# A change to a kernel

A Trainium2 kernel in Tile for eight cores. Each change is traced through the code before it is run; then its result is given, and at the end why.

## The inputs

From the reference program:

~~~python
D_MODEL = 2048
BATCH = 1
SEQ = 256
DEPTH = 1
CHUNK = 64
Q_BLOCK = 128
MIX_WIDTH = D_MODEL
DIFF_HEADS = 4
DIFF_QK_DIM = 128
DIFF_V_DIM = 2 * DIFF_QK_DIM
DIFF_WIDTH = DIFF_HEADS * DIFF_V_DIM
GMLP_CHUNK = 128
GMLP_GROUPS = 8
GMLP_GROUP_DIM = 128
GMLP_WIDTH = GMLP_GROUPS * GMLP_GROUP_DIM
IN_DIM = 3 * DIFF_HEADS * 2 * DIFF_QK_DIM // 2 * 2 // 2 * 1 + 0
IN_DIM = 2 * (DIFF_HEADS * 2 * DIFF_QK_DIM) + DIFF_WIDTH + 2 * GMLP_WIDTH
NUM_BUCKETS = 32
MAX_DISTANCE = 128
FFN_HIDDEN = ((8 * D_MODEL // 3 + 255) // 256) * 256
PLE_DIM = 256
EPS = 1e-6
NEG_INF = -1e30
N_META = 16
POOL_WIDTH = D_MODEL
POOL_WINDOWS = (2, 4, 8, 16)
N_POOL_GROUPS = len(POOL_WINDOWS)
POOL_GROUP = POOL_WIDTH // N_POOL_GROUPS
CONV_WIDTH = D_MODEL
CONV_K = 3
N_BRANCHES = 2
FFN_HIDDEN_2 = ((8 * D_MODEL // 3 + 255) // 256) * 256
IN_PROJ_WIDTH = POOL_WIDTH + 3 * CONV_WIDTH + N_BRANCHES * D_MODEL
_drawn_inputs = setup_float32
def setup_float32(seed=0):
    out = dict(first_inputs(seed))
    for name, value in second_inputs(seed + 1).items():
        if name != "x":
            out[name + "_2"] = value
    return out
def setup_float32(seed=0):
    import zlib
    import numpy as np
    out = dict(_drawn_inputs(seed))
    spreads = {}
    factors = {'lambda_k1': 2.957,
     'lambda_q2': 2.884,
     'gmlp_ln_b': 7.168,
     'norm_mix_g_2': 2.977,
     'b_gate_2': 8.0,
     'pool_scale_2': 30.933,
     'norm_ffn_g_2': 14.984,
     'norm_final_g_2': 7.719}
    for name, (base, spread) in spreads.items():
        noise = np.random.default_rng([zlib.crc32(name.encode()), seed]).standard_normal(out[name].shape)
        drawn = base * np.exp(spread * noise) if base else spread * noise
        out[name] = __import__('jax').numpy.asarray(drawn.astype(out[name].dtype))
    for name, factor in factors.items():
        out[name] = (out[name] * factor).astype(out[name].dtype)
    return out
def setup_inputs():
    return {k: jnp.asarray(v).astype(jnp.bfloat16) for k, v in setup_float32(0).items()}
~~~

## The kernel

This version passes the check below. Parts that the changes do not touch are left out, as marked.

~~~python
import heapq
import numpy as np
import concourse.bass as bass
import concourse.tile as tile
from concourse import mybir
BF = mybir.dt.bfloat16
F32 = mybir.dt.float32
I32 = mybir.dt.int32
ALU = mybir.AluOpType
ACT = mybir.ActivationFunctionType
AX = mybir.AxisListType
GROUPS = [list(range(8))]
EPS = 1e-6
SCALE = 128 ** -0.5
NEG = -1e30
D = 2048
HID = 704
SLOT = 3072
W8 = ("core_a", "core_b", "hbm")
def input_shard_spec():
    return {
        "w_out": (None, None, W8),
# ... lines 23 to 39 left out
def _bucket_onehot():
    first = [0, 1, 2, 3, 4, 5, 6, 7, 8, 12, 16, 23, 32, 46, 64, 91]
    table = np.zeros((32, 384), np.float32)
    for i in range(383):
        delta = i - 255
        n = abs(delta)
        b = max(k for k in range(16) if n >= first[k])
        table[b + (16 if delta > 0 else 0), i] = 1.0
    return table
def _core_table():
    t = np.zeros((8, 128, 8), np.float32)
    for r in range(8):
        g = r // 2
        t[r, :, 0] = 1.0 if r < 4 else 0.0
        t[r, :, 1] = 0.0 if r < 4 else 1.0
        t[r, :, 2] = 1.0 if g >= 1 else 0.0
        t[r, :, 3] = 1.0 if g >= 2 else 0.0
        t[r, :, 4] = 1.0 if g >= 3 else 0.0
        t[r, :, 5] = 1.0 / (2, 4, 8, 16)[g]
        t[r, :, 6] = 0.8 if r < 4 else 0.0
    return t
V_LAM = 0
V_SUB = 4
V_FFN = 8
V_MIX = 16
V_FFN2 = 18
V_PSC = 20
V_FG = 22
V_CW = 24
V_BGA = 30
V_BGB = 32
def kernel(tc: tile.TileContext, ins: dict, outs: list) -> None:
    nc = tc.nc
    V, S, P, T, G = nc.vector, nc.scalar, nc.gpsimd, nc.tensor, nc.sync
    out = outs[0]
    from contextlib import ExitStack
    with ExitStack() as stack:
        cp = stack.enter_context(tc.tile_pool(name="const", bufs=1))
        wp = stack.enter_context(tc.tile_pool(name="wts", bufs=18))
        evp = stack.enter_context(tc.tile_pool(name="ev", bufs=4))
        sp = stack.enter_context(tc.tile_pool(name="act", bufs=2))
        tp = stack.enter_context(tc.tile_pool(name="tmp", bufs=2))
        pm = stack.enter_context(tc.tile_pool(name="pm", bufs=6, space=bass.MemoryType.PSUM))
        ps = stack.enter_context(tc.tile_pool(name="ps", bufs=2, space=bass.MemoryType.PSUM))
        dp = stack.enter_context(tc.tile_pool(name="dram", bufs=1, space=bass.MemoryType.DRAM))
# ... lines 85 to 99 left out
        def wdma(dst, src):
            i = G.dma_start(out=dst, in_=src)
            if hold[0] is not None:
                tc.add_manual_dep(
# ... lines 104 to 110 left out
            if len(wdmas) >= w:
                tc.add_manual_dep(
# ... lines 113 to 125 left out
        def run_due():
            if clk[2]:
                return
            clk[2] = True
            while due and due[0][0] <= clk[0]:
                resume(heapq.heappop(due)[2])
            clk[2] = False
        def cmm(o, w_, x_, **kw):
            T.matmul(o, w_, x_, **kw)
            if not idle[0]:
                n = 1
                for d in x_.shape[1:]:
                    n *= d
                clk[0] += max(n / 1950.0, 0.16)
        def resume(g):
            try:
                d = next(g)
            except StopIteration:
                return
            clk[3] += 1
            heapq.heappush(due, (clk[0] + d, clk[3], g))
        dv = [0.0]
        def use(c):
            dv[0] = max(dv[0], clk[0]) + c
            return dv[0] - clk[0]
        def spawn(g):
            clk[3] += 1
            heapq.heappush(due, (clk[0], clk[3], g))
            run_due()
        def flush():
            clk[0] += clk[1]
            clk[1] = 0.0
            run_due()
# ... lines 159 to 171 left out
        def until(t):
            flush()
            idle[0] = True
            while due and due[0][0] <= t:
                clk[0] = max(clk[0], due[0][0])
                run_due()
            idle[0] = False
            clk[0] = max(clk[0], t)
        def mm(o, w_, x_, **kw):
            lastmm[0] = T.matmul(o, w_, x_, **kw)
            n = 1
            for d in x_.shape[1:]:
                n *= d
            clk[1] += n / 1950.0
            if not clk[2] and clk[1] > 0.35:
                flush()
        def slot():
            return wp.tile([128, SLOT], BF, name="w", tag="w")
# ... lines 190 to 195 left out
        ones_w = cp.tile([128, 256], BF, name="ones_w")
        V.memset(ones_w[:], 1.0)
        def warm(n):
            p_ = ps.tile([128, 256], F32, name="wup", tag="ps")
            for _ in range(n):
                T.matmul(p_[:, :], ones_w[:, 0:128], ones_w[:], start=True, stop=True)
# ... lines 202 to 205 left out
        identf = cp.tile([128, 128], F32, name="identf")
        S.dma_start(out=identf[:], in_=ident_d[:, :])
        g1r = cp.tile([16, 128], BF, name="g1r")
# ... lines 209 to 213 left out
        vecA = cp.tile([16, 128], BF, name="vecA")
        vecB = cp.tile([64, 128], BF, name="vecB")
        V.memset(vecA[:], 0.0)
        V.memset(vecB[:], 0.0)
        def pdma(after=None, **kw):
            i = P.dma_start(**kw)
            if after is not None:
                tc.add_manual_dep(
                    i.ins,
                    wdmas[after].ins.name,
                    mybir.DependencyInfo(mybir.DependencyClass.Sync, mybir.DependencyReason.DATA),
                    reason="stream order",
                )
        def vload(t, row, n, src, after=None):
            pdma(after, out=t[row : row + n, :], in_=src.rearrange("(n c) -> n c", c=128))
        rbc = cp.tile([32, 1], BF, name="rbc")
# ... lines 230 to 257 left out
        ctab = cp.tile([128, 8], F32, name="ctab")
# ... lines 259 to 277 left out
        gbs = cp.tile([1, 256], BF, name="gbs")
# ... lines 279 to 283 left out
        negr = cp.tile([1, 128], BF, name="negr")
        V.memset(negr[:], 0.0)
        V.memset(negr[:, 0:64], NEG)
        ones_b = cp.tile([128, 1], BF, name="ones_b")
        V.memset(ones_b[:], 1.0)
        ones_f = cp.tile([128, 128], F32, name="ones_f")
        V.memset(ones_f[:], 1.0)
        identb = cp.tile([128, 128], BF, name="identb")
        V.tensor_copy(identb[:], identf[:])
        def rsq(dst, v, parts=128):
            y = tp.tile([128, 2], F32, name="rsq_y")
            m = tp.tile([128, 2], F32, name="rsq_m")
            y0, y1 = y[:parts, 0:1], y[:parts, 1:2]
            m0, m1 = m[:parts, 0:1], m[:parts, 1:2]
            V.tensor_scalar(y0.bitcast(I32), v.bitcast(I32), -0.5, float(0x5F3759DF), op0=ALU.mult, op1=ALU.add)
            yield 0.2
            V.scalar_tensor_tensor(m0, v, y0, y0, op0=ALU.mult, op1=ALU.mult)
            yield 0.25
            V.scalar_tensor_tensor(y1, m0, 3.0, y0, op0=ALU.subtract, op1=ALU.mult)
            yield 0.2
            V.scalar_tensor_tensor(m1, v, y1, y1, op0=ALU.mult, op1=ALU.mult)
            yield 0.25
            V.scalar_tensor_tensor(dst, m1, 12.0, y1, op0=ALU.subtract, op1=ALU.mult)
            yield 0.2
        RD = D ** 0.5 / 16.0
        pg = ps.tile([128, 16], BF, name="pg", tag="ps")
        T.transpose(pg[:, :], g1r[:, :], identb[:16, :16])
        g1 = cp.tile([128, 16], F32, name="g1")
        V.tensor_copy(g1[:], pg[:, :])
        rxc, rxb, xdg = [None, None], [None, None], [None, None]
        def x_chain(h):
            sx = tp.tile([128, 2], F32, name="sx")
            sq = tp.tile([128, 2048], BF, name="sqx", tag="sq", bufs=1)
# ... lines 317 to 319 left out
            v = tp.tile([128, 1], F32, name="vx")
            V.scalar_tensor_tensor(v[:], sx[:, 0:1], D * EPS, sx[:, 1:2], op0=ALU.add, op1=ALU.add)
            r0 = tp.tile([128, 1], F32, name="r0")
            yield 0.2
            yield from rsq(r0[:], v[:])
            r = cp.tile([128, 1], F32, name=f"rxc{h}")
            V.tensor_scalar(r[:], r0[:], RD, None, op0=ALU.mult)
            rxc[h] = r
            dg = tp.tile([128, 128], F32, name="dg", bufs=2)
            V.tensor_scalar(dg[:], identf[:], r[:, 0:1], None, op0=ALU.mult)
            xdg[h] = dg
        def x_spread(h):
            p_ = ps.tile([128, 128], F32, name="prb", tag="ps")
            T.matmul(p_[:, :], ones_f[:], xdg[h][:], start=True, stop=True)
            rb = cp.tile([128, 128], F32, name=f"rxb{h}")
            V.tensor_copy(rb[:], p_[:, :])
            rxb[h] = rb
            done.add(("x", h))
        def x_transpose(h):
            for q in range(4):
                if q < 2:
                    pt = ps.tile([128, 4, 128], BF, name="pt", tag="ps")
                else:
                    pt = pm.tile([128, 4, 128], BF, name="ptm", tag="pm")
# ... lines 344 to 356 left out
        pq = [pm.tile([128, 4, 128], F32, name="pq", tag="pm") for h in range(2)]
        pv_ = [pm.tile([128, 256], F32, name="pvn", tag="pm") for h in range(2)]
# ... lines 359 to 378 left out
        bdram = dp.tile([128 * 384], BF, name="bdram")
        bias = cp.tile([128, 256], BF, name="bias")
        vtA = cp.tile([128, 16], F32, name="vtA")
        neglam = cp.tile([128, 1], F32, name="lam")
        sub = cp.tile([128, 2], F32, name="sub")
        wst = cp.tile([128, 2, 128], BF, name="wst")
        hT = [cp.tile([128, 2, 128], F32, name=f"hT{h}") for h in range(2)]
        lnbm = early[:, 2304:2560]
        lngm = cp.tile([128, 256], BF, name="lngm")
        gbm = cp.tile([1, 256], BF, name="gbm")
        def bias_chain():
            V.tensor_copy(rbb, rbc[:, 0:1].to_broadcast([32, 128]))
            yield 1.3
            pb = pm.tile([128, 384], F32, name="pb", tag="pm")
# ... lines 393 to 402 left out
        def vecs_chain():
            pvA = ps.tile([128, 16], BF, name="pvA", tag="ps")
            T.transpose(pvA[:, :], vecA[:, :], identb[:16, :16])
            V.tensor_copy(vtA[:], pvA[:, :])
            prod = tp.tile([128, 2], F32, name="prod", bufs=1)
# ... lines 408 to 411 left out
            pl = ps.tile([128, 2], F32, name="pl", tag="ps")
            T.matmul(pl[:, :], ones_f[:], prod[:], start=True, stop=True)
            el = tp.tile([128, 2], F32, name="el", bufs=1)
# ... lines 415 to 419 left out
        def gmlp_setup_chain():
            pt = ps.tile([128, 2, 128], BF, name="pt", tag="ps")
            for j in range(2):
                T.transpose(pt[:, j, :], wsn[:, j, :], identb[:])
            V.tensor_copy(wst[:], pt[:, :, :])
            V.memset(wst[64:128, :, 0:64], 0.0)
            V.tensor_scalar(lngm[:], lngB, ctab[:, 1:2], 1.0 / 16.0, op0=ALU.mult, op1=ALU.mult)
            V.tensor_scalar(lnbm, lnb, ctab[:, 1:2], None, op0=ALU.mult)
            V.tensor_scalar(gbm[:], gbs[:], ctab[0:1, 1:2], None, op0=ALU.mult)
            yield 0.0
        turns = [0, 0]
        def turn(h):
            turns[h] += 1
            return f"s{h}{turns[h] % 2}"
        def gather(dst, src, h, stream=None):
            with tc.collective(
                replica_groups=GROUPS, shared_outs=[dst], sems=1, stream=stream or turn(h)
            ) as cc:
                inc = cc.remote_dma_broadcast_einops(
                    dst, src, remote_sem=cc.sems[0], repeat="R p f -> S p R f"
                )
                cc.wait_inc(cc.sems[0], inc, acquire=[dst])
        def all2all(dst, src, h):
            with tc.collective(
                replica_groups=GROUPS, shared_outs=[dst], sems=1, stream=turn(h)
            ) as cc:
                inc = cc.remote_dma_broadcast_einops(
                    dst, src, remote_sem=cc.sems[0], rearrange="R p S f -> S p R f"
                )
                cc.wait_inc(cc.sems[0], inc, acquire=[dst])
        EVW = 292
        def ev_tile(w):
            t = evp.tile([128, 8, EVW], BF, name="ev", tag="ev")
            return t[:, :, :].rearrange("p a b -> p (a b)")[:, : 8 * w].rearrange("p (a b) -> p a b", a=8)
        def kview(ev, w=128):
            return ev[:, :, : 2 * w].rearrange("p r (j t) -> p r j t", j=2)
        def put_ss(src, col, hx):
            sq = tp.tile([128, 2, 128], BF, name="sqh")
            S.activation(sq[:], hx[:, :, :], ACT.Square)
            def rest(eps=D * EPS / 8):
                p_ = ps.tile([128, 1], F32, name="pss", tag="ps")
                for j in range(2):
                    T.matmul(p_[:, :], sq[:, j, :], ones_b[:], start=(j == 0), stop=(j == 1))
                return V.tensor_scalar(src[:, col : col + 1], p_[:, :], eps, None, op0=ALU.add)
            return rest
        def get_r(ev, col, r):
            ss = tp.tile([128, 1], F32, name="ssr")
            V.tensor_reduce(ss[:], ev[:, :, col : col + 1], axis=AX.XY, op=ALU.add)
            yield 0.2
            yield from rsq(r, ss[:])
        def diag(ev, col):
            r = tp.tile([128, 1], F32, name="rr")
            yield from get_r(ev, col, r[:])
            dg = tp.tile([128, 128], F32, name="dg", bufs=2)
            V.tensor_scalar(dg[:], identf[:], r[:, 0:1], RD, op0=ALU.mult, op1=ALU.mult)
            return dg
        def spread(dg):
            p_ = ps.tile([128, 128], F32, name="prb", tag="ps")
            T.matmul(p_[:, :], ones_f[:], dg[:], start=True, stop=True)
            rb = sp.tile([128, 144], F32, name="rb")
            V.tensor_copy(rb[:, 0:128], p_[:, :])
            return rb
# ... lines 482 to 497 left out
        def load_rows(name):
            src = ins[name]
            if len(src.shape) == 3:
                src = src.rearrange("o k n -> (o k) n")
            views = []
            for c in range(6):
                m = 128 if c < 5 else 64
                w = slot()
                for a in range(2):
                    wdma(w[:m, a * 1024 : (a + 1) * 1024], src[c * 128 : c * 128 + m, a * 1024 : (a + 1) * 1024])
                views.append(w[:m, :D])
            return views
        def glu_load(wv, a, b):
            wdma(wv[:, :, 0:HID], a)
            G.dma_start(out=wv[:, :, HID : HID + 64], in_=b[:, :, 640:HID])
            wdma(wv[:, :, HID + 64 : 2 * HID], b[:, :, 0:640])
        def glu_tile(w, j, s_):
            o_ = j * 128 + s_ * (HID + 64)
            return w[:, o_ : o_ + 128]
# ... lines 517 to 535 left out
                    w = slot()
                    wv = f1v[c] = w[:, : 4 * HID].rearrange("p (k n) -> p k n", k=2)
                    wdma(wv[:, :, 0:HID], w1[:, ks, :])
                    G.dma_start(out=wv[:, :, HID : HID + 64], in_=w3[:, ks, 640:HID])
                else:
                    wv = f1v[c]
                    wdma(wv[:, :, HID + 64 : 2 * HID], w3[:, ks, 0:640])
                    f1.extend(wv[:, j, :] for j in range(2))
        f1_load(range(6))
        metan = late[0:16, :D]
        metao = cp.tile([16, 256], BF, name="metao")
        pn = late[:, 2048:2560].rearrange("p (h d) -> p h d", h=2)
        gfin = cp.tile([128, 256], BF, name="gfin")
        vtB = cp.tile([128, 64], F32, name="vtB")
        hb = cp.tile([128, 4], F32, name="hb")
        hps = cp.tile([128, 2], F32, name="hps")
        metaT = cp.tile([128, 2, 16], BF, name="metaT")
        pT = cp.tile([128, 2, 256], BF, name="pT")
        cdg = cp.tile([128, 6, 128], BF, name="cdg")
        def gload(row, n, src):
            G.dma_start(out=vecB[row : row + n, :], in_=src.rearrange("(n c) -> n c", c=128))
        small += [
            lambda: gload(V_MIX, 2, ins["norm_mix_g_2"][:]),
            lambda: gload(V_FG, 2, ins["final_norm_g"][:]),
            lambda: gload(V_FFN2, 2, ins["norm_ffn_g_2"][:]),
            lambda: gload(V_PSC, 2, ins["pool_scale_2"][:]),
            lambda: gload(V_CW, 6, ins["conv_w_2"].rearrange("k d -> (k d)")),
            lambda: gload(V_BGA, 2, ins["b_gate_2"][bass.ds(o256, 256)]),
            lambda: gload(V_BGB, 2, ins["b_gate_2"][bass.ds(o256 + 2048, 256)]),
            lambda: G.dma_start(out=metan, in_=ins["meta_tokens_2"][:, :]),
            lambda: G.dma_start(out=metao[:], in_=ins["meta_tokens_2"][:, bass.ds(o256, 256)]),
            lambda: G.dma_start(out=pn, in_=ins["p"].rearrange("a b (h t) d -> t (a b h) d", h=2)),
            lambda: G.dma_start(out=gfin[:], in_=ins["norm_final_g_2"][:].partition_broadcast(128)),
        ]
        f2, plg, plu, poolw, convw, wo, wi2 = [], [], [], [], [], [], []
        def mid_load(after):
            hold[0] = after
            f1_load(range(10, 16))
            window[0] = 4
            f2[:] = load_rows("ffn_w2")
            plg[:] = load_cols("pl_w_gate", 16, 256, 8)
            plu[:] = load_cols("pl_w_up", 2, 256, 2)
            w_in2 = ins["w_in_2"].rearrange("(k p) n -> p k n", p=128)
            for c in range(8):
                if c == 1:
                    window[0] = 3
                w = slot()
                wv = w[:, :].rearrange("p (k s n) -> p k s n", k=2, s=6)
                for k in range(2):
                    wdma(
                        wv[:, k, :, :],
                        w_in2[:, 2 * c + k, :].rearrange("p (s m) -> p s m", s=6)[:, :, bass.ds(o256, 256)],
                    )
                wi2.extend([wv[:, i, :, :] for i in range(2)])
            w = slot()
            wv = w[:, :1024].rearrange("p (k n) -> p k n", k=4)
            wdma(wv, ins["pool_w_2"].rearrange("o (k p) n -> p (o k) n", p=128))
            poolw[:] = [wv[:, i, :] for i in range(4)]
            convw[:] = load_cols("conv_out_w_2", 16, 256, 8)
            wo[:] = load_cols("w_o_2", 16, 256, 8)
        wgu = ins["w_gate_up_2"].rearrange("(k p) n -> p k n", p=128)
        og = G.snap(pid * HID)
        og2 = G.snap(pid * HID + 8 * HID)
        gu, dn = [], []
        def dn_load():
            src = ins["w_down_2"].rearrange("(r q) n -> q r n", r=8)
            tails = None
            for r in range(8):
                if r % 2 == 0:
                    w = slot()
                wv = w[:, (r % 2) * 1280 : (r % 2 + 1) * 1280].rearrange("p (j n) -> p j n", j=5)
                wdma(wv, src[0:640, r, :].rearrange("(j p) n -> p j n", p=128))
                dn.append([wv[:, j, :] for j in range(5)])
            w = slot()
            wv = w[0:64, :2048].rearrange("p (r n) -> p r n", r=8)
            wdma(wv, src[640:704, :, :])
            for r in range(8):
                dn[r].append(wv[:, r, :])
        def gu_load(cs, after=None):
            hold[0] = after
            for c in cs:
                w = slot()
                wv = w[:, : 4 * HID].rearrange("p (k n) -> p k n", k=2)
                ks = slice(2 * c, 2 * c + 2)
                glu_load(wv, wgu[:, ks, bass.ds(og, HID)], wgu[:, ks, bass.ds(og2, HID)])
                gu.extend(wv[:, i, :] for i in range(2))
        def late_setup():
            pvB = ps.tile([128, 64], BF, name="pvB", tag="ps")
            T.transpose(pvB[:, :], vecB[:, :], identb[:64, :64])
            V.tensor_copy(vtB[:], pvB[:, :])
            V.tensor_scalar(hb[:], vtB[:, V_BGA : V_BGA + 4], 0.5, None, op0=ALU.mult)
            yield 0.2
            for i in range(6):
                S.activation(cdg[:, i, :], identb[:], ACT.Copy, scale=vtB[:, V_CW + i : V_CW + i + 1])
            V.tensor_scalar(hps[:], vtB[:, V_PSC : V_PSC + 2], 0.5, None, op0=ALU.mult)
            msq = tp.tile([16, D], BF, name="msq", tag="sq", bufs=1)
            mss = tp.tile([16, 1], F32, name="mss", bufs=1)
            S.activation(msq[:], metan, ACT.Square, accum_out=mss[:])
            yield 2.0
            V.tensor_scalar(mss[:], mss[:], D * EPS, None, op0=ALU.add)
            yield 0.2
            mr = tp.tile([16, 1], F32, name="mr", bufs=1)
            yield from rsq(mr[:], mss[:], parts=16)
            V.tensor_scalar(metao[:], metao[:], mr[:, 0:1], RD, op0=ALU.mult, op1=ALU.mult)
            yield 0.5
            pt = ps.tile([128, 2, 16], BF, name="pt", tag="ps")
            for j in range(2):
                T.transpose(pt[:, j, :], metao[:, j * 128 : (j + 1) * 128], identb[:16, :16])
            for j in range(2):
                V.tensor_scalar(metaT[:, j, :], pt[:, j, :], vcol(V_MIX, j), None, op0=ALU.mult)
            for k in range(2):
                pt = ps.tile([128, 2, 128], BF, name="pt", tag="ps")
                for h in range(2):
                    T.transpose(pt[:, h, :], pn[:, h, k * 128 : (k + 1) * 128], identb[:])
                V.tensor_copy(pT[:, k, :].rearrange("p (h t) -> p h t", h=2), pt[:, :, :])
        def vcol(c, j=0):
            if c < 16:
                return vtA[:, c + j : c + j + 1]
            return vtB[:, c + j : c + j + 1]
        kT, vN = [None, None], [None, None]
        mixed = [None, None]
        gms = [None, None]
        GL = 3.0
        psgs = [None, None]
        gdum = cp.tile([1, 1], F32, name="gdum")
        def psg_start(h):
            psg = pm.tile([128, 2, 128], F32, name="psg", tag="pm")
            for j in range(2):
                c = slice(j * 128, (j + 1) * 128)
                cmm(
                    psg[:, j, :], lnbm[:, c], wst[:, j, :], start=(j == 0), stop=False, skip_group_check=True
                )
                cmm(psg[:, j, :], ones_w[0:1, 0:128], gbm[:, c], start=False, stop=False, skip_group_check=True)
            psgs[h] = psg
        def gmlp_chain(h, evs, gN, uT):
            yield 1.2 if h == 0 else 2.0
            mv = tp.tile([128, 2], F32, name="mv")
            V.bn_aggr(mv[:], evs[:, 4:8, :].rearrange("p r c -> p (r c)"))
            yield 0.2
            ve = tp.tile([128, 1], F32, name="ve")
            V.tensor_scalar(ve[:], mv[:, 1:2], EPS, None, op0=ALU.add)
            rs = tp.tile([128, 1], F32, name="rs")
            yield 0.2
            g = rsq(rs[:], ve[:])
            yield next(g)
            vn = sp.tile([128, 256], BF, name="vn")
            V.scalar_tensor_tensor(vn[:], gN[:], mv[:, 0:1], lngm[:], op0=ALU.subtract, op1=ALU.mult)
            yield from g
            while h == 1 and "outA" not in done:
                yield 0.05
            wsr = sp.tile([128, 2, 128], BF, name="wsr")
            S.activation(wsr[:], wst[:], ACT.Copy, scale=rs[:, 0:1])
            yield 1.1 if h == 0 else 0.7
            while h == 1 and "pssA" not in done:
                yield 0.05
            psg = psgs[h]
            for j in range(2):
                c = slice(j * 128, (j + 1) * 128)
                cmm(psg[:, j, :], vn[:, c], wsr[:, j, :], start=False, stop=True, skip_group_check=True)
            yield 0.3
            while ("dgo", h) not in done:
                yield 0.05
            gm = sp.tile([128, 2, 128], F32, name="gm", tag="g3")
            V.tensor_tensor(gm[:], psg[:, :, :], uT[:], op=ALU.mult)
            gms[h] = gm
            done.add(("gm", h))
        def stat_chain(h, gN, uT):
            yield 0.2
            while h == 1 and "msrc0" not in done:
                yield 0.05
            st = sp.tile([128, 6], F32, name="st")
            V.bn_stats(st[:], gN[:])
            evs = sp.tile([128, 8, 6], F32, name="evs")
            gather(evs[:], st[:], h)
            yield 0.4
            spawn(gmlp_chain(h, evs, gN, uT))
        def mix_chain(h):
            n = 128 * (h + 1)
            rb2 = rxb[h][:].unsqueeze(1).to_broadcast([128, 2, 128])
            rc_ = rxc[h][:, 0:1]
            qT = sp.tile([128, 2, 128], BF, name="qT")
            kT[h] = cp.tile([128, 2, 128], BF, name=f"kT{h}")
            vN[h] = cp.tile([128, 256], BF, name=f"vN{h}")
            uT = sp.tile([128, 2, 128], F32, name="uT", tag="g1")
            while h == 1 and ("dgo", 0) not in done:
                yield 0.05
            gN = sp.tile([128, 256], F32, name="gN", tag="g2")
            if h == 1:
                S.activation(gN[:], pv_[h][:, :], ACT.Gelu_apprx_tanh, scale=rc_)
            while h == 1 and "msrc0" not in done:
                yield 0.05
            V.scalar_tensor_tensor(kT[h][:], pq[h][:, 2:4, :], 1.0, rb2, op0=ALU.mult, op1=ALU.mult)
            V.scalar_tensor_tensor(qT[:], pq[h][:, 0:2, :], SCALE, rb2, op0=ALU.mult, op1=ALU.mult)
            if h == 0:
                S.activation(gN[:], pv_[h][:, :], ACT.Gelu_apprx_tanh, scale=rc_)
            spawn(stat_chain(h, gN, uT))
            plg_ = pm.tile([128, 2, n], F32, name="plog", tag="pm")
            for m in range(2):
                cmm(
                    plg_[:, m, :], identb[:], bias[:, 256 - n : 256], start=(m == 0), stop=False, skip_group_check=True
                )
                cmm(
                    plg_[:, m, n - 64 : n], negr[:], ones_w[0:1, 0:64], start=False, stop=False, skip_group_check=True
                )
            yield 0.3 if h == 0 else 0.8
            if h == 1:
                S.activation(uT[:], kT[h][:], ACT.Gelu_apprx_tanh)
            for m in (1, 0):
                for b in range(h + 1):
                    cmm(
                        plg_[:, m, b * 128 : (b + 1) * 128],
                        qT[:, m, :],
                        kT[b][:, m, :],
                        start=False,
                        stop=(b == h),
                        skip_group_check=True,
                    )
            nb = tp.tile([128, 2], F32, name="nb")
            yield 0.4
            while h == 1 and "msrc0" not in done:
                yield 0.05
            V.tensor_reduce(nb[:], plg_[:, :, :], axis=AX.X, op=ALU.max, negate=True)
            pr = sp.tile([128, 2, 256], BF, name="pr", tag="pg")
            sm = tp.tile([128, 2], F32, name="sm")
# ... lines 760 to 770 left out
            pat = ps.tile([128, 2, 2, 128], BF, name="pat", tag="ps")
# ... lines 772 to 774 left out
            atT = sp.tile([128, 2, 2, 128], BF, name="atT")
            V.tensor_copy(atT[:, :, : h + 1, :], pat[:, :, : h + 1, :])
            rc = tp.tile([128, 2], F32, name="rc")
# ... lines 778 to 782 left out
            po = pm.tile([128, 2, 256], F32, name="po", tag="pm")
# ... lines 784 to 789 left out
            o1 = tp.tile([128, 256], F32, name="o1", tag="os")
            S.activation(o1[:], po[:, 1, :], ACT.Copy, scale=rc[:, 1:2])
            yield 0.7 + 0.2 * h
            o = sp.tile([128, 256], BF, name="o")
# ... lines 794 to 796 left out
            osq = tp.tile([128, 256], BF, name="osq")
            oss = tp.tile([128, 1], F32, name="oss")
# ... lines 799 to 802 left out
            ov = tp.tile([128, 1], F32, name="ov")
            V.tensor_scalar(ov[:], oss[:], 256 * EPS, None, op0=ALU.add)
            orr = tp.tile([128, 1], F32, name="orr")
            yield 0.2
            yield from rsq(orr[:], ov[:])
            dgo = sp.tile([128, 128], BF, name="dgo")
# ... lines 809 to 813 left out
            pon = pm.tile([128, 2, 128], F32, name="pon", tag="pm")
# ... lines 815 to 819 left out
            src = sp.tile([128, 2, 128], BF, name="msrc", tag="src", bufs=4)
# ... lines 821 to 831 left out
            mixed[h] = kview(ev)
            yield GL - 0.6 if h == 0 else GL + 0.7
            done.add(("mixed", h))
        def proj(dstps, w, mv, ncol=2):
            for c in range(ncol):
                for k in range(16):
                    mm(
                        dstps[:, c, :],
                        w[k][:, c * 128 : (c + 1) * 128],
                        mv[:, k // 2, k % 2, :],
                        start=(k == 0),
                        stop=(k == 15),
                    )
        evh = [None, None]
        rbs = [None, None]
        def norm_chain(h, p_, gain, key, first=False):
# ... lines 848 to 850 left out
            src = sp.tile([128, EVW], BF, name="hsrc", tag="hs")
# ... lines 852 to 868 left out
            evh[h] = ev
            if key == "gu" and h == 1:
                done.add("hB")
            yield GL - 0.6 if first and h == 0 else GL
            done.add((key, h))
            dg = yield from diag(ev, 256)
# ... lines 875 to 877 left out
        def out_half(h):
            p_ = pm.tile([128, 2, 128], F32, name="pout", tag="pm")
# ... lines 880 to 890 left out
                        mixed[h][:, k // 2, k % 2, :],
                        start=False,
                        stop=(k == 15),
                        skip_group_check=True,
                    )
            flush()
            spawn(norm_chain(h, p_, V_FFN, "f1", True))
            if h == 0:
                done.add("outA")
        hid = [None, None]
        hidg = [[None, None], [None, None]]
        def evac_chain(h, key, p_, j0):
            while (key + "r", h) not in done:
                yield 0.1
            rbv = rbs[h][:, 0:128].unsqueeze(1)
            m = 2 if j0 < 4 else 1
            n = 4 if j0 < 4 else 3
            ab = tp.tile([128, 4, 128], BF, name="ab", bufs=3)
            V.tensor_tensor(ab[:, :n, :], p_[:, :n, :], rbv.to_broadcast([128, n, 128]), op=ALU.mult)
            use(0.6 if j0 < 4 else 0.55)
            abv = ab[:, : 2 * m, :].rearrange("p (i s) t -> p i s t", s=2)
            sl = tp.tile([128, 2, 128], BF, name="sl", bufs=3)
            S.activation(sl[:, :m, :], abv[:, :, 0, :], ACT.Silu)
            if j0 == 4:
                up = tp.tile([64, 128], BF, name="upx")
                V.tensor_copy(up[:], ab[64:128, 2, :])
                s6 = tp.tile([64, 128], BF, name="s6")
                S.activation(s6[:], ab[0:64, 2, :], ACT.Silu)
            yield 1.0
            use(0.25)
            V.tensor_tensor(hid[h][:, j0 : j0 + m, :], sl[:, :m, :], abv[:, :, 1, :], op=ALU.mult)
            if j0 == 4:
                V.tensor_tensor(hid[h][0:64, 5, :], s6[:], up[:], op=ALU.mult)
            if key == "gu" and j0 > 0:
                i = j0 // 4
                while h == 0 and i == 1 and "hB" not in done:
                    yield 0.05
                hg_ = slot()[:, :].rearrange("p (r f) -> p r f", r=8)
                gather(hg_, hid[h][:, 3 * i : 3 * i + 3, :].rearrange("p j t -> p (j t)"), h)
                hidg[h][i] = hg_
                yield GL + 1.2
                done.add(("hg", i, h))
                return
            yield 0.3
            done.add((key, "hid", j0, h))
        def ffn1(h, w, key, outer=()):
            wait((key, h))
            mv = kview(evh[h])
            hid[h] = sp.tile([128, 6, 128], BF, name="hid")
            if key == "gu":
                V.memset(hid[h][64:128, 5, :], 0.0)
            if outer:
                banks = [pm.tile([128, 4, 128], F32, name="pf1", tag="pm") for _ in range(3)]
                for k in range(16):
                    if k in outer:
                        yield
                    for j in range(5):
                        for s in range(2):
                            mm(
                                banks[j // 2][:, 2 * (j % 2) + s, :],
                                glu_tile(w[k], j, s),
                                mv[:, k // 2, k % 2, :],
                                start=(k == 0 and j % 2 == 0 and s == 0),
                                stop=(k == 15),
                                skip_group_check=True,
                            )
                    mm(
                        banks[2][:, 2, :],
                        w[k][:, 640:768],
                        mv[:, k // 2, k % 2, :],
                        start=False,
                        stop=(k == 15),
                        skip_group_check=True,
                    )
                flush()
                for i, j0 in enumerate((0, 2, 4)):
                    spawn(evac_chain(h, key, banks[i], j0))
                yield
                return
            for j0 in (0, 2, 4):
                js = [j for j in (j0, j0 + 1) if j < 5]
                p_ = pm.tile([128, 4, 128], F32, name="pf1", tag="pm")
                for i, j in enumerate(js):
                    for s in range(2):
                        for k in range(16):
                            mm(
                                p_[:, 2 * i + s, :],
                                glu_tile(w[k], j, s),
                                mv[:, k // 2, k % 2, :],
                                start=(k == 0),
                                stop=(k == 15),
                            )
                if j0 == 4:
                    for k in range(16):
                        mm(
                            p_[:, 2, :],
                            w[k][:, 640:768],
                            mv[:, k // 2, k % 2, :],
                            start=(k == 0),
                            stop=(k == 15),
                        )
                flush()
                spawn(evac_chain(h, key, p_, j0))
                yield
        def sum_chain(h, ev):
            yield GL + 0.8
            p_ = pm.tile([128, 256], F32, name="psum8", tag="pm")
            for r in range(8):
                cmm(p_[:, :], identb[:], ev[:, r, :], start=(r == 0), stop=(r == 7))
            yield 0.3
            hv = hT[h][:].rearrange("p j t -> p (j t)")
            src = sp.tile([128, 2, 128], BF, name="h2src", tag="src", bufs=4)
            V.tensor_tensor(src[:].rearrange("p j t -> p (j t)"), hv, p_[:, :], op=ALU.add)
            ev = ev_tile(256)
            gather(ev, src[:].rearrange("p j t -> p (j t)"), h)
            V.tensor_tensor(hv, hv, p_[:, :], op=ALU.add)
            evh[h] = ev
            use(0.7)
            yield 0.6 + GL
            done.add(("h2", h))
        def ffn2(h, w):
            for j0 in (0, 2, 4):
                wait(("f1", "hid", j0, h))
            src = sp.tile([128, 8, 256], BF, name="rsrc", tag="rs")
            sv = src[:].rearrange("p s (j t) -> p (s j) t", j=2)
            for q in range(4):
                p_ = pm.tile([128, 4, 128], F32, name="pf2", tag="pm")
                order = [(c, k) for c in range(4) for k in range(5)]
                tail = [(c, 5) for c in range(4)]
                order = tail + order if q % 2 else order + tail
                for n, (c, k) in enumerate(order):
                    m = 128 if k < 5 else 64
                    mm(
                        p_[:, c, :],
                        w[k][:, (4 * q + c) * 128 : (4 * q + c + 1) * 128],
                        hid[h][:m, k, :],
                        start=(n == 0),
                        stop=(n == 23),
                        skip_group_check=True,
                    )
                if q % 2 == 0:
                    V.tensor_copy(sv[:, 4 * q : 4 * q + 4, :], p_[:, :, :])
                else:
                    S.activation(sv[:, 4 * q : 4 * q + 4, :], p_[:, :, :], ACT.Copy)
                flush()
                if q < 3:
                    yield
            ev = ev_tile(256)
            all2all(ev, src[:], h)
            spawn(sum_chain(h, ev))
            yield
        upT = cp.tile([128, 2, 256], F32, name="upT")
        def ple_up():
            p_ = pm.tile([128, 2, 256], F32, name="pup", tag="pm")
            for c in range(2):
                for k in range(2):
                    mm(
                        p_[:, c, :], plu[k][:, c * 128 : (c + 1) * 128], pT[:, k, :], start=(k == 0), stop=(k == 1)
                    )
            S.activation(upT[:], p_[:, :, :], ACT.Copy, scale=0.5)
        def ple_chain(h, p_):
            th = tp.tile([128, 2, 128], F32, name="th", tag="e", bufs=6)
            S.activation(th[:], p_[:, :, :], ACT.Tanh, scale=0.5)
            yield 0.5
            uv = upT[:, :, h * 128 : (h + 1) * 128]
            use(1.6)
            V.scalar_tensor_tensor(th[:], th[:], 1.0, uv, op0=ALU.add, op1=ALU.mult)
            V.tensor_tensor(hT[h][:], hT[h][:], th[:], op=ALU.add)
            width = 144 if h == 0 else 128
            pre = width - 128
            src = sp.tile([128, EVW], BF, name="hsrc", tag="hs")
            rest1 = put_ss(src, 2 * width, hT[h])
            hg = tp.tile([128, 2, 128], F32, name="hg", tag="e", bufs=6)
            for j in range(2):
                V.tensor_scalar(hg[:, j, :], hT[h][:, j, :], vcol(V_FG, j), None, op0=ALU.mult)
            rest2 = put_ss(src, 2 * width + 1, hg)
            for j in range(2):
                V.tensor_scalar(
                    src[:, j * width + pre : (j + 1) * width], hg[:, j, :], vcol(V_MIX, j), None, op0=ALU.mult
                )
                if pre:
                    V.tensor_copy(src[:, j * width : j * width + pre], metaT[:, j, :])
            yield 2.2
            while h == 1 and ("psrc", 0) not in done:
                yield 0.05
            rest1()
            rest2(0.0)
            ev = ev_tile(2 * width + 2)
            gather(ev, src[:, : 2 * width + 2], h)
            evh[h] = ev
            hgs[h] = hg
            yield GL
            done.add(("w2", h))
            pre = 16 if h == 0 else 0
            wd = 128 + pre
            r1 = tp.tile([128, 1], F32, name="r1c")
            r2 = tp.tile([128, 1], F32, name="r2c")
            v2 = tp.tile([128, 1], F32, name="v2c")
            ssg = tp.tile([128, 1], F32, name="ssg")
            yield from get_r(ev, 2 * wd, r1[:])
            dg = tp.tile([128, 2, 128], F32, name="dg2", bufs=1)
            V.tensor_reduce(ssg[:], ev[:, :, 2 * wd + 1 : 2 * wd + 2], axis=AX.XY, op=ALU.add)
            V.scalar_tensor_tensor(v2[:], ssg[:], r1[:, 0:1], r1[:], op0=ALU.mult, op1=ALU.mult)
            V.tensor_scalar(v2[:], v2[:], RD * RD, D * EPS, op0=ALU.mult, op1=ALU.add)
            yield 0.2
            yield from rsq(r2[:], v2[:])
            V.scalar_tensor_tensor(r2[:], r2[:], RD * RD, r1[:], op0=ALU.mult, op1=ALU.mult)
            V.tensor_scalar(dg[:, 0, :], identf[:], r1[:, 0:1], RD, op0=ALU.mult, op1=ALU.mult)
            V.tensor_scalar(dg[:, 1, :], identf[:], r2[:, 0:1], None, op0=ALU.mult)
            yield 2.8 if h == 0 else 1.5
            prb = ps.tile([128, 2, 128], F32, name="prb", tag="ps")
            T.matmul(prb[:, :, :], ones_f[:], dg[:], start=True, stop=True)
            rb = sp.tile([128, 144], F32, name="rb")
# ... lines 1104 to 1110 left out
        def ple(h):
            wait(("h2", h))
            p_ = pm.tile([128, 2, 128], F32, name="pple", tag="pm")
            proj(p_, plg, kview(evh[h]))
            flush()
            spawn(ple_chain(h, p_))
        ubuf = cp.tile([128, 2, 272], F32, name="ubuf")
        cvbuf = cp.tile([128, 2, 272], BF, name="cvbuf")
# ... lines 1119 to 1123 left out
        def pool_chain(h, p_):
# ... lines 1125 to 1135 left out
            for i in range(4):
                o0 = t0 - (16 - 2 * st) if st < 8 else t0
                n = t0 + 128 - o0
                b = tp.tile([128, 2, 144], F32, name=f"pool{i % 2}", bufs=1)
# ... lines 1140 to 1151 left out
            psrc = sp.tile([128, 2, 128], BF, name="psrc", tag="src", bufs=4)
# ... lines 1153 to 1158 left out
            use(0.4)
            yield 0.4 + GL + (1.4 if h else 0.0)
            plm[h] = tp.tile([128, 2, 2, 128], BF, name="plmine")
            V.tensor_copy(plm[h][:].rearrange("p r j t -> p r (j t)"), evp[:, bass.ds(pair, 2), :])
            yield 0.4
            done.add(("pl", h))
        def conv_chain(h, p_):
# ... lines 1166 to 1173 left out
            vv = tp.tile([128, 2, 144], F32, name="vv", tag="e", bufs=6)
# ... lines 1175 to 1178 left out
            pcv = ps.tile([128, 2, 128], F32, name="pcv", tag="ps")
# ... lines 1180 to 1186 left out
            cv = tp.tile([128, 2, 128], F32, name="cv", tag="e", bufs=6)
# ... lines 1188 to 1191 left out
        def gc_chain(h, p_):
            while ("w2r", h) not in done:
                yield 0.1
            wd = 144 if h == 0 else 128
            gcs[h] = tp.tile([128, 2, 144], F32, name="gc", tag="e", bufs=6)
            rf = rbs[h][:, 0:wd].unsqueeze(1).to_broadcast([128, 2, wd])
            V.tensor_tensor(gcs[h][:, :, :wd], p_[:, :, :], rf, op=ALU.mult)
            use(0.37)
            done.add(("gc", h))
        def gb_chain(h, p_):
            while ("cv", h) not in done:
                yield 0.1
            csrc = sp.tile([128, 2, 128], BF, name="csrc", tag="src", bufs=4)
            V.tensor_tensor(csrc[:], p_[:, :, :], cvs[h][:], op=ALU.mult)
            evc_[h] = ev_tile(256)
            gather(evc_[h], csrc[:].rearrange("p j t -> p (j t)"), h)
            yield 0.6 + GL
            done.add(("cvg", h))
        def gate_chain(h, p_, i):
# ... lines 1211 to 1213 left out
            gx = tp.tile([128, 2, 128], F32, name="gx", tag="e", bufs=6)
# ... lines 1215 to 1230 left out
        def win2(h):
# ... lines 1232 to 1234 left out
            gates[h] = sp.tile([128, 2, 2, 128], F32, name="gt", tag="pg")
            def seg(s, full):
                n = wd if full else 128
                p_ = pm.tile([128, 2, n], F32, name="pw2", tag="pm")
# ... lines 1239 to 1249 left out
            if h == 0:
                p2 = [pm.tile([128, 2, wd], F32, name="pw2", tag="pm") for _ in range(2)]
# ... lines 1252 to 1280 left out
            p_ = pm.tile([128, 2, 2, 128], F32, name="pw2", tag="pm")
# ... lines 1282 to 1299 left out
        def ya_chain(h, pa):
            while ("gate", 0, h) not in done:
                yield 0.1
            ya = tp.tile([128, 2, 128], F32, name="ya", tag="e", bufs=6)
            V.tensor_tensor(ya[:], pa[:, :, :], gates[h][:, 0, :, :], op=ALU.mult)
            use(0.335)
            yas[h] = ya
            done.add(("ya", h))
        def yb_chain(h, pb_):
            while ("ya", h) not in done or ("gate", 1, h) not in done:
                yield 0.1
            yb = tp.tile([128, 2, 128], F32, name="yb", tag="e", bufs=6)
            V.tensor_tensor(yb[:], pb_[:, :, :], gates[h][:, 1, :, :], op=ALU.mult)
            src = sp.tile([128, 2, 128], BF, name="ysrc", tag="src", bufs=4)
            V.tensor_tensor(src[:], yas[h][:], yb[:], op=ALU.add)
            ev = ev_tile(256)
            gather(ev, src[:].rearrange("p j t -> p (j t)"), h)
            evh[h] = ev
            yield 0.9 + GL
            done.add(("y", h))
        def branch_a(h):
            wait(("pl", h))
            pa = pm.tile([128, 2, 128], F32, name="pya", tag="pm")
            for c in range(2):
                for k in range(4):
                    mm(
                        pa[:, c, :], poolw[k][:, c * 128 : (c + 1) * 128], plm[h][:, k // 2, k % 2, :],
                        start=(k == 0), stop=(k == 3),
                    )
            flush()
            spawn(ya_chain(h, pa))
        def branch_b(h):
            wait(("cvg", h))
            pb_ = pm.tile([128, 2, 128], F32, name="pyb", tag="pm")
            proj(pb_, convw, kview(evc_[h]))
            flush()
            spawn(yb_chain(h, pb_))
        def wo_half(h):
            wait(("y", h))
            p_ = pm.tile([128, 2, 128], F32, name="pwo", tag="pm")
            proj(p_, wo, kview(evh[h]))
            flush()
            spawn(norm_chain(h, p_, V_FFN2, "gu"))
        gf32 = []
        ssall = cp.tile([128, 2, 17], F32, name="ssall")
        def final_setup():
            g_ = sp.tile([128, 256], F32, name="gf32", tag="g1")
            S.activation(g_[:], gfin[:], ACT.Copy, scale=RD)
            gf32.append(g_)
            V.memset(ssall[:, :, 16:17], D * EPS)
        def down(h):
            pp = [pm.tile([128, 128], F32, name="pdn", tag="pm") for _ in range(2)]
            for c in range(2):
                mm(pp[c][:, :], hT[h][:, c, :], identf[:], start=True, stop=False)
            src = sp.tile([128, EVW], BF, name="fsrc", tag="hs")
            ss = tp.tile([128, 2], F32, name="ssf", bufs=1)
            def part(i, c):
                order = [(r, j) for r in range(8) for j in range(3 - i)]
                tail = [(r, 2) for r in range(8)] if i else []
                order = tail + order if c else order + tail
                for n, (r, j) in enumerate(order):
                    m = 64 if i == 1 and j == 2 else 128
                    mm(
                        pp[c][:, :],
                        hidg[h][i][:m, r, j * 128 : (j + 1) * 128],
                        dn[r][3 * i + j][:m, c * 128 : (c + 1) * 128],
                        start=False,
                        stop=(i == 1 and n == 23),
                    )
                flush()
            wait(("hg", 0, h))
            part(0, 0)
            part(0, 1)
            yield
            wait(("hg", 1, h))
            for c in range(2):
                part(1, c)
                spawn(stat_chain2(h, c, pp[c], src, ss))
            spawn(final_chain(h, src, ss))
            yield
        def stat_chain2(h, c, p_, src, ss):
            yield 0.2
            sq = tp.tile([128, 128], BF, name="sqf")
            S.activation(sq[:], p_[:, :], ACT.Square, accum_out=ss[:, c : c + 1])
            V.tensor_tensor(
                src[:, c * 128 : (c + 1) * 128], p_[:, :], gf32[0][:, c * 128 : (c + 1) * 128], op=ALU.mult
            )
            done.add(("st", c, h))
        def final_chain(h, src, ss):
            while ("st", 1, h) not in done:
                yield 0.1
            gather(ssall[:, h, 0:16].rearrange("p (r c) -> p r c", r=8), ss[:], h, f"e{h}")
            ev2 = ev_tile(256)
            gather(ev2, src[:, :256], h)
            yield 1.3
            st = tp.tile([128, 1], F32, name="ssr")
            V.tensor_reduce(st[:], ssall[:, h, :], axis=AX.X, op=ALU.add)
            yield 0.2
            r = tp.tile([128, 1], F32, name="rfin")
            yield from rsq(r[:], st[:])
            yield 0.3
            fo = sp.tile([128, 8, 256], BF, name="fo", tag="rs")
            o2 = out.rearrange("o t d -> (o t) d")
            for a, b, e in ((0, 2, V), (2, 4, S), (4, 7, V), (7, 8, S)):
                if e is V:
                    V.tensor_scalar(fo[:, a:b, :], ev2[:, a:b, :], r[:, 0:1], None, op0=ALU.mult)
                else:
                    S.activation(fo[:, a:b, :], ev2[:, a:b, :], ACT.Copy, scale=r[:, 0:1])
            for a, b in ((0, 2), (2, 4), (4, 8)):
                G.dma_start(
                    out=o2[h * 128 : (h + 1) * 128, a * 256 : b * 256],
                    in_=fo[:, a:b, :].rearrange("p r c -> p (r c)"),
                )
            done.add(("out", h))
        x_transpose(0)
        spawn(x_chain(0))
        spawn(bias_chain())
        s1(0, 0)
        x_transpose(1)
        spawn(x_chain(1))
        s1(1, 0)
        s1(0, 1)
        until(11.0)
        spawn(vecs_chain())
        s1(0, 2)
        s1(1, 1)
        until(14.4)
        s1(0, 3, [0])
        spawn(gmlp_setup_chain())
        x_spread(0)
        s1(0, 3, [1])
        x_spread(1)
        s1(0, 3, [2, 3])
        until(17.75)
        wait(("x", 0))
        spawn(mix_chain(0))
        s1(1, 2, range(2))
        psg_start(0)
        s1(1, 2, range(2, 4))
        s1(1, 3)
        wait(("x", 1))
        print("S1B", clk[0])
        spawn(mix_chain(1))
        psg_start(1)
        fill[0] = 5.0
        out_half(0)
        fa = ffn1(0, f1, "f1", outer=(7,))
        next(fa)
        fill[0] = 0.0
        out_half(1)
        next(fa)
        fb = ffn1(1, f1, "f1", outer=(5,))
        next(fb)
        spawn(late_setup())
        for _ in ffn2(0, f2):
            pass
        ple_up()
        next(fb)
        ple(0)
        for _ in ffn2(1, f2):
            pass
        wa = win2(0)
        for _ in range(3):
            next(wa)
        ple(1)
        for _ in wa:
            pass
        branch_a(0)
        branch_b(0)
        wb = win2(1)
        next(wb)
        gu_load(range(8), lastmm[0])
        dn_load()
        next(wb)
        next(wb)
        wo_half(0)
        for _ in wb:
            pass
        ga = ffn1(0, gu, "gu", outer=(3, 9))
        next(ga)
        branch_a(1)
        branch_b(1)
        next(ga)
        wo_half(1)
        next(ga)
        final_setup()
        gb = ffn1(1, gu, "gu")
        next(gb)
        next(gb)
        next(gb)
        da = down(0)
        next(da)
        next(da)
        db = down(1)
        next(db)
        next(db)
        wait(("out", 0))
        wait(("out", 1))
~~~

## The check

Each version is built for the chip and then run in the instruction-level simulator with its race detector on. The run must end, and the outputs must be finite and agree with the reference within bounds. A version can fail by a data race, a semaphore race, a deadlock, NaN or inf, wrong values, a read of memory that it has not written, or a refusal by the build. The simulator fills memory that was never written with NaN and refuses most reads of bytes that still belong to an earlier tile. Tile gives a tile its slot at its first write; tiles of one tag take their slots in the order in which the code first writes them, while other ready work may be reordered; a deadlock over slots is found when the kernel is built.

## Change 1, to the kernel above

~~~diff
--- before.py
+++ after.py
@@ -638,16 +638,19 @@
             yield from rsq(mr[:], mss[:], parts=16)
             V.tensor_scalar(metao[:], metao[:], mr[:, 0:1], RD, op0=ALU.mult, op1=ALU.mult)
             yield 0.5
+            yield 0.5
             pt = ps.tile([128, 2, 16], BF, name="pt", tag="ps")
             for j in range(2):
                 T.transpose(pt[:, j, :], metao[:, j * 128 : (j + 1) * 128], identb[:16, :16])
             for j in range(2):
                 V.tensor_scalar(metaT[:, j, :], pt[:, j, :], vcol(V_MIX, j), None, op0=ALU.mult)
+            yield 0.4
             for k in range(2):
                 pt = ps.tile([128, 2, 128], BF, name="pt", tag="ps")
                 for h in range(2):
                     T.transpose(pt[:, h, :], pn[:, h, k * 128 : (k + 1) * 128], identb[:])
                 V.tensor_copy(pT[:, k, :].rearrange("p (h t) -> p h t", h=2), pt[:, :, :])
+                yield 0.7
         def vcol(c, j=0):
             if c < 16:
                 return vtA[:, c + j : c + j + 1]
@@ -993,7 +996,7 @@
                 spawn(evac_chain(h, key, p_, j0))
                 yield
         def sum_chain(h, ev):
-            yield GL + 0.8
+            yield GL + 0.8 + 0.6 * h
             p_ = pm.tile([128, 256], F32, name="psum8", tag="pm")
             for r in range(8):
                 cmm(p_[:, :], identb[:], ev[:, r, :], start=(r == 0), stop=(r == 7))
@@ -1453,8 +1456,8 @@
         spawn(late_setup())
         for _ in ffn2(0, f2):
             pass
+        next(fb)
         ple_up()
-        next(fb)
         ple(0)
         for _ in ffn2(1, f2):
             pass
@@ -1475,7 +1478,7 @@
         wo_half(0)
         for _ in wb:
             pass
-        ga = ffn1(0, gu, "gu", outer=(3, 9))
+        ga = ffn1(0, gu, "gu", outer=(4, 10))
         next(ga)
         branch_a(1)
         branch_b(1)
~~~

### Trace

1. Hunks in order.
   - `late_setup`: one more `yield 0.5` before the metaT transposes, a `yield 0.4` before the `k` loop, and a `yield 0.7` inside it. This touches tag "ps" (2 banks), `metaT` and `pT`.
   - `sum_chain`: first delay becomes `GL + 0.8 + 0.6 * h`, so h=1 goes from 3.8 to 4.4. This moves `psum8` (tag "pm", 6 banks), the "src" tile and the "ev" tile.
   - `next(fb)` now precedes `ple_up()`. This touches `pup` (pm), `plu`, `pT` and the three `pf1` banks.
   - `outer=(3, 9)` becomes `(4, 10)`. This changes where `branch_a(1)`, `branch_b(1)` and `wo_half(1)` sit among the matmuls of `ga`, and may affect weight slots (tag "w", 18).

2. The yields are Python yields: later statements are emitted only when the model clock is due. Is `pT` still written before `ple_up` reads `pT[:, k, :]`? Delays up to the k=1 copy are 0.2 + 2.0 + 0.2 + rsq (0.2+0.25+0.2+0.25+0.2 = 1.1) + 0.5 + 0.5 + 0.4 + 0.7 = 5.6. `spawn(late_setup())` is followed by `ffn2(0, f2)`: 4 trips of 24 matmuls with 128 columns, 96·128/1950 = 6.3. Each trip calls `flush()`, which runs due chains. That alone exceeds 5.6, though by only 0.7 plus chain granularity.

3. Step 2 leaves out the moved call. `next(fb)` now runs k=5..15 first: 11·11 matmuls, 121·128/1950 = 7.9, flushed whenever `clk[1] > 0.35`. The clock at `ple_up` is therefore at least 14.2 after the spawn. Both `pT` copies are emitted long before, and the trailing yield only ends the generator.

4. Who reads `metaT`? `ple_chain(0)`, through `V.tensor_copy(src[:, j * width : j * width + pre], metaT[:, j, :])`, is spawned after `ple_up`. Its write is due at 0.2+2.0+0.2+1.1+0.5+0.5 = 4.5. It is written first, under the same name.

5. Can a "ps" bank be held over a new yield? `pt` [128,2,16] is transposed and read by both `V.tensor_scalar` calls before `yield 0.4`. Each `pt` in the loop is read by `V.tensor_copy` before `yield 0.7`. Nothing is live across a new yield, so two banks still suffice. `mr` and `mss` (bufs=1) are last read before the new yields.

6. Does the swap overfill "pm"? At `ple_up`, three `pf1` banks of `fb` may await `evac_chain`, `psum8` of h=0 may add one, and `pup` one: 5 of 6. Each `pf2` is evacuated in its own trip. `pple` of h=0 comes after `wait(("h2", 0))`, and `psum8` has had its last read emitted by then; so it is again at most 5, as `S.activation(upT[:], ...)` already reads `pup`. Body of `wait` is left out.

7. Does the swap close a cycle over weight slots? `fb` needs f1 tiles, loaded ahead of `plu` (`mid_load` loads f1, f2, plg, plu in turn). Running `fb` first frees the 8 f1 tiles earlier and holds the one `plu` tile longer. `fb` requires no tile loaded after `plu`. No cycle.

8. `upT` is first read in `ple_chain` via `uv`, spawned by `ple(0)`, after `ple_up`. The write stays first.

9. `sum_chain(1)`: could `psum8` meet six live banks during `win2(0)`? It is emitted about 4.4 after `ffn2(1)`. One full segment costs 2·16·144/1950 = 2.36, so the two `p2` tiles and a third are live: 3 + 1 = 4. Parts of `win2` and `seg` are left out, so this count rests on the printed allocations. `ple(1)` still has `wait(("h2", 1))` before reading `evh[1]`, so a later `done` delays it and does not expose the old ev tile.

10. `outer=(4, 10)`: does `ga` need more gu tiles before `branch_b(1)` and `wo_half(1)` free convw and wo? Each tile holds two k. Before: k=0..2 uses c=0,1; now k=0..3 uses c=0,1. Before: k up to 8 uses c=0..4; now up to 9 also c=0..4. The required tiles are identical, so no new slot cycle.

11. Banks there: three `pf1`, `pya`, `pyb`, and a possible gate tile make 6. `pwo` of h=1 comes after `wait(("y", 1))`, when `ya_chain` has read `pya` and `yb_chain` has read `pyb`. `start` is on k=0 only, unaffected by yields; the accumulation banks belong to `ga` alone, so no `first_mm` clears them (the Trainium skill, PSUM — Partial Sum Buffer: it clears the whole bank).

12. `evac_chain(0)` with i=1 waits for "hB", set by `norm_chain(1, ..., "gu")`, spawned in `wo_half(1)` before the last `next(ga)`. It still resolves.

13. No fault was found. The riskiest access is `ple_up`'s read of `pT` after the stretched `late_setup`; it closes with the 14.2 against 5.6 count given by the moved `next(fb)`. The residual risk lies in left-out lines around `win2`. The forecast is a pass.

Verdict before the run: it passes the check (chance of passing: 91 in 100).

### Result

The version passed the check.

## Why change 1 passed

A near version read memory that it had not written, or went out of bounds:

~~~text
concourse.bass_interp.WorkerFailure: Worker process crashed during simulation: 1 (exit code 1), 2 (exit code 1), 3 (exit code 1), 4 (exit code 1), 5 (exit code 1), 6 (exit code 1), 7 (exit code 1), 8 (exit code 1)
Worker 1 raised RuntimeError: Attempt to read data for sbuf tensor pT_250 (id: 49) accessed memory that's uninitialized
(The other workers' errors are in this exception's `raised`, and on stderr.)
~~~

From that version to this one:

~~~diff
--- before.py
+++ after.py
@@ -1457,6 +1457,6 @@
         for _ in ffn2(0, f2):
             pass
+        next(fb)
         ple_up()
-        next(fb)
         ple(0)
         for _ in ffn2(1, f2):
@@ -1479,5 +1479,5 @@
         for _ in wb:
             pass
-        ga = ffn1(0, gu, "gu", outer=(3, 9))
+        ga = ffn1(0, gu, "gu", outer=(4, 10))
         next(ga)
         branch_a(1)
~~~

`ple_up` could most easily have broken on `pT`. `late_setup` is a Python generator, so its `V.tensor_copy(pT[:, k, :]...)` exists only once the model clock has resumed it. A read traced earlier has no writer to depend on. This rule comes from the code.

`ffn2(0, f2)` issues 96 matmuls of 128 columns, about 6.3 on that clock. `mm` flushes only past 0.35, so every six matmuls (0.394), and each yield is rounded up to such a step. Leaving aside left-over time and other chains, the yields cost 1, 6, 1, 5, 2, 2 and 2 steps to the first `pT` copy (19), plus 2 to the second (21). `ffn2(0)` supplies about 16.

The near version called `ple_up()` there, and its message reports `pT_250` uninitialized. In the passing order `next(fb)` comes first and adds 121 matmuls, about 20 full flushes, so both copies precede `ple_up()`. Before the change the copies needed only about 15 steps, which narrowly fitted.

The near version also differs in `outer=(4, 10)`. That call is issued after `ple_up()`, so it cannot supply the missing write.

On a chip. No chip run of this version is shown, and a pass in the simulator leaves that open.

The trace in hindsight. Step 3 decided it: `next(fb)` runs before `ple_up()`. Step 2 is false: "That alone exceeds 5.6". The nominal sum is 5.6, but at 0.394 per flush the second copy needs about 21 steps, roughly 8.3, against 6.3. The near run shows at least one copy missing. Step 4's 4.5 is likewise nominal, about 17 steps or 6.7 in practice, still covered. Step 13 repeats 14.2 against 5.6, where 8.3 is the working figure; the conclusion stands. Steps 6, 7, 9 and 11 rested partly on left-out bodies (`wait`, `load_cols`, `win2`, `seg`, `gate_chain`); the pass settles their bank and slot doubts for this build.

To carry over. When yields are added to a generator that emits a buffer's write, count resumptions in flush steps, each yield rounded up, and compare them with the matmuls traced before the first reader. The plain sum of delays is too short.
